# A change to a kernel

A Trainium2 kernel in Tile. Each change is traced through the code before it is run; then its result is given, and at the end why.

## The inputs

From the reference program:

~~~python
D_MODEL = 1024
BATCH = 1
SEQ = 512
DEPTH = 2
HEAD_DIM = 64
N_HEADS = D_MODEL // HEAD_DIM
MIX_WIDTH = N_HEADS * HEAD_DIM
NSA_HEADS = N_HEADS // 2
NSA_KV = 2
NSA_GROUP = NSA_HEADS // NSA_KV
FOX_HEADS = N_HEADS // 4
SB_HEADS = N_HEADS - NSA_HEADS - FOX_HEADS
ROPE_DIM = HEAD_DIM // 4
ROPE_THETA = 500000.0
CMP_LEN = 32
CMP_STRIDE = 16
CMP_HIDDEN = 2 * HEAD_DIM
SEL_LEN = 64
SEL_TOPN = 16
WINDOW = 512
FORCE_SCORE = 1.0e4
Q_BLOCK = 128
SEL_Q_BLOCK = 64
N_GROUPS = 4
EXPERTS_PER_GROUP = 8
N_EXPERTS = N_GROUPS * EXPERTS_PER_GROUP
EXPERT_TOPK = 2
D_EXPERT = D_MODEL // 2
MOE_CHUNK = 256
EPS = 1e-6
NEG = -1e30
KV_W = NSA_KV * HEAD_DIM
IN_SIZES = (NSA_HEADS * HEAD_DIM, KV_W, KV_W, KV_W, KV_W, KV_W, KV_W, NSA_HEADS * 3,
            FOX_HEADS * HEAD_DIM, FOX_HEADS * HEAD_DIM, FOX_HEADS * HEAD_DIM, FOX_HEADS,
            SB_HEADS * HEAD_DIM, SB_HEADS * HEAD_DIM, SB_HEADS * HEAD_DIM)
D_IN = sum(IN_SIZES)
_drawn_inputs = setup_inputs
def setup_inputs(seed: int = 0) -> dict:
    key = jax.random.key(seed)
    ks = jax.random.split(key, 24)
    L, D = DEPTH, D_MODEL
    def nrm(k, shape, s):
        return s * jax.random.normal(k, shape, jnp.float32)
    return {
        'x': nrm(ks[0], (BATCH, SEQ, D), 1.0),
        'c': nrm(ks[1], (BATCH, D), 1.0),
        'norm1_g': 1.0 + nrm(ks[2], (L, D), 0.02),
        'norm2_g': 1.0 + nrm(ks[3], (L, D), 0.02),
        'ada_w': nrm(ks[4], (L, D, 6 * D), 0.5 * D ** -0.5),
        'ada_b': nrm(ks[5], (L, 6 * D), 0.02),
        'w_in': nrm(ks[6], (L, D, D_IN), D ** -0.5),
        'b_forget': 2.0 + nrm(ks[7], (L, FOX_HEADS), 0.1),
        'cmp_pos_k': nrm(ks[8], (L, CMP_LEN, HEAD_DIM), 0.1),
        'cmp_w1_k': nrm(ks[9], (L, CMP_LEN * HEAD_DIM, CMP_HIDDEN), (CMP_LEN * HEAD_DIM) ** -0.5),
        'cmp_w2_k': nrm(ks[10], (L, CMP_HIDDEN, HEAD_DIM), CMP_HIDDEN ** -0.5),
        'cmp_pos_v': nrm(ks[11], (L, CMP_LEN, HEAD_DIM), 0.1),
        'cmp_w1_v': nrm(ks[12], (L, CMP_LEN * HEAD_DIM, CMP_HIDDEN), (CMP_LEN * HEAD_DIM) ** -0.5),
        'cmp_w2_v': nrm(ks[13], (L, CMP_HIDDEN, HEAD_DIM), CMP_HIDDEN ** -0.5),
        'out_norm_g': 1.0 + nrm(ks[14], (L, MIX_WIDTH), 0.02),
        'w_out': nrm(ks[15], (L, MIX_WIDTH, D), MIX_WIDTH ** -0.5),
        'router_group_w': nrm(ks[16], (L, D, N_GROUPS), D ** -0.5),
        'router_group_b': nrm(ks[17], (L, N_GROUPS), 0.01),
        'router_expert_w': nrm(ks[18], (L, D, N_EXPERTS), D ** -0.5),
        'router_expert_b': nrm(ks[19], (L, N_EXPERTS), 0.01),
        'expert_w1': nrm(ks[20], (L, N_EXPERTS, D, D_EXPERT), D ** -0.5),
        'expert_w3': nrm(ks[21], (L, N_EXPERTS, D, D_EXPERT), D ** -0.5),
        'expert_w2': nrm(ks[22], (L, N_EXPERTS, D_EXPERT, D), D_EXPERT ** -0.5),
        'final_g': 1.0 + nrm(ks[23], (D,), 0.02),
    }
def setup_inputs(seed=0):
    import zlib
    import numpy as np
    out = dict(_drawn_inputs(seed))
    spreads = {}
    factors = {'norm1_g': 4.274,
     'norm2_g': 3.572,
     'b_forget': 5.503,
     'cmp_pos_k': 8.0,
     'out_norm_g': 4.489,
     'router_group_b': 8.0,
     'router_expert_b': 7.085,
     'final_g': 2.903}
    for name, (base, spread) in spreads.items():
        noise = np.random.default_rng([zlib.crc32(name.encode()), seed]).standard_normal(out[name].shape)
        drawn = base * np.exp(spread * noise) if base else spread * noise
        out[name] = __import__('jax').numpy.asarray(drawn.astype(out[name].dtype))
    for name, factor in factors.items():
        out[name] = (out[name] * factor).astype(out[name].dtype)
    return out
~~~

## The kernel

This version passes the check below. Parts that the changes do not touch are left out, as marked.

~~~python
import math
from contextlib import ExitStack
import numpy as np
import concourse.bass as bass
import concourse.tile as tile
from concourse import mybir
from concourse.bass import ds
F32 = mybir.dt.float32
F32R = mybir.dt.float32r
BF = mybir.dt.bfloat16
I32 = mybir.dt.int32
AF = mybir.ActivationFunctionType
OP = mybir.AluOpType
AX = mybir.AxisListType.X
PSUM = bass.MemoryType.PSUM
D, S, L = 1024, 512, 2
NE, DE = 32, 512
EPS = 1e-6
NEG = -1e30
NK = D // 128
NT = S // 128
THETA = 500000.0
LOG_EXP = "natural_log_exp_and_others"
C_ID, C_SEL, C_PM, C_VALID, C_ONE, C_IOTA, C_I16, C_TOK, C_PART, CF_W = 0, 128, 129, 130, 131, 132, 197, 213, 217, 218
NOWHERE = 4096.0
R_COS, R_SIN, R_CCOS, R_CSIN, R_W = 0, 512, 1024, 1088, 1152
# ... lines 27 to 29 left out
MOD = {"sh1": 0, "sc1": 1, "g1": 2, "sh2": 3, "sc2": 4, "g2": 5}
def constants():
# ... lines 32 to 36 left out
    def tables(pos):
        ang = pos.astype(np.float32)[None, :] * inv[d % 8].astype(np.float32)[:, None]
        c, s = np.cos(ang), np.sin(ang)
        c[d >= 16] = 1.0
        s[d < 8] *= -1
        s[d >= 16] = 0.0
        return c, s
    tab = np.zeros((128, R_W), np.float32)
    tab[:, R_COS:R_COS + 512], tab[:, R_SIN:R_SIN + 512] = tables(np.arange(512))
    end = np.tile(np.arange(32) * 16 + 31, 2)
# ... lines 47 to 74 left out
HELD = 2
FREED = "r0 r2 r1 r5 t0 t1 r4 r3"
PT_K = 0, 1024, 1792, 2304
PT_W = 2560
BUFS = {"L": 10, "B": 4, "v": 1, "W": 8, "P": 4, "o": 6, "us": 4}
ROT = [i ^ 8 if i < 16 else i for i in range(32)]
ORDER = (
# ... lines 82 to 84 left out
UNITS = ("sb", "nsa", "fox")
LAST = (3, 2, 1, 0)
XTP = "pj"
MIX = "tab W o P us sm ss v cp cpt ada_s PT PTs"
class K:
    def __init__(self, ctx, tc, a, taps=None, layers=(0, 1), moe=True):
# ... lines 91 to 93 left out
        self.P = ctx.enter_context(tc.tile_pool(name="persist", bufs=1))
        self.R = ctx.enter_context(tc.tile_pool(name="rows", bufs=1, space=bass.MemoryType.DRAM))
        self.free = ["ring"] * RING
        self.ring = ctx.enter_context(tc.tile_pool(name="ring", bufs=RING))
        self.tiles, self.todo = {}, []
# ... lines 99 to 120 left out
    def loads(self, l):
        st = [s for s in self.steps(l) if s != ("lead", 1)]
        if ("lead", 0) in st:
            st.remove(("lead", 0))
            st.insert(4, ("v", 2))
        return st
# ... lines 127 to 170 left out
    def pump(self):
        wait = False
        for x in list(self.todo):
            key, src, shape = x
# ... lines 175 to 178 left out
            if slot is None:
                if own:
                    return
                wait = True
            elif own or not wait:
                self.todo.remove(x)
                self.free.remove(slot)
                self.load(slot, key, src, shape)
    def load(self, slot, key, src, shape):
        x = self.slot(slot, shape, "ring_" + "_".join(map(str, key)))
        load = self.nc.sync.dma_start(out=x, in_=src)
        if self.stay:
            self.tc.keep_in_program_order(load)
        self.tiles[key] = x, slot
        return load
    def early(self, behind=None):
        slots = FREED.split()
# ... lines 196 to 203 left out
        for s in slots:
            i = next(i for i, x in enumerate(self.todo) if (x[0] == once[s] if s in once else x[0] not in once.values()))
            load = self.load(s, *self.todo.pop(i))
            if behind is not None:
                self.tc.add_manual_dep(load.ins, behind.ins.name, mybir.DependencyInfo(
                    mybir.DependencyClass.Sync, mybir.DependencyReason.DATA), reason="behind the first tokens")
        self.stay = False
    def slot(self, slot, shape, name):
        pool, n = {"ring": (self.ring, RING), "B": (self.P, BUFS["B"])}.get(slot) or ((self.T if slot[0] == "t" else self.M), 1)
        return pool.tile(shape, F32, name=name, tag=slot, bufs=n)
    def get(self, *key):
        if key not in self.tiles:
            self.pump()
        return self.tiles[key][0]
    def done(self, *key):
        slot = self.tiles.pop(key)[1]
        if slot[0] != "t":
            self.free.append(slot)
        self.pump()
    def tap(self, name, ap):
        if name in self.taps:
            self.nc.sync.dma_start(out=self.taps[name], in_=ap)
    def ev(self, out, in_):
        self.flip ^= 1
        if self.flip:
            self.nc.scalar.copy(out, in_)
        else:
            self.nc.vector.tensor_copy(out, in_)
    def split(self, hi, lo, x, he=None, le=None):
        (he or self.nc.scalar.copy)(hi, x)
        (le or self.nc.vector).tensor_sub(lo, x, hi)
    def t4(self, tag, shape, dt, name):
        return (self.P if tag == "L" else self.M).tile(shape, dt, name=name, tag=tag, bufs=BUFS[tag])
    def bank(self, name="bank"):
        if self.nb == 8:
            tag = "up" if name == "up" else "b"
        else:
            tag = "T" if name in ("T", "Sc", "hn", "lg", "cmp_p", "cmp_q", "cmp_r") else "pj"
        return self.ps.tile([128, 512], F32, name=name, tag=tag, bufs={"b": 6, "up": 2, "T": 2, "pj": 2}[tag])
    def banks2(self, name):
        return self.ps.tile([128, 2, 512], F32, name=name, tag="S", bufs=2)
    def run(self):
# ... lines 246 to 248 left out
        self.cT = P.tile([128, NK], F32, name="cT")
        nc.gpsimd.dma_start(out=self.cT, in_=a["c"])
        self.x = P.tile([128, NT, D], F32, name="x")
        self.cf = P.tile([128, CF_W], F32, name="cf")
# ... lines 253 to 256 left out
        self.sa = P.tile([128, L, A_W], F32, name="sa")
        nc.gpsimd.dma_start(out=self.sa, in_=a["sa"])
        self.consts()
        self.mods = {l: P.tile([128, 32], F32, name=f"mods{l}") for l in self.layers}
        for l in self.layers:
            self.layer = l
            with ExitStack() as c:
                self.M = c.enter_context(self.tc.tile_pool(name=f"mix{l}", bufs=1, reuse_waits="tile"))
                self.ps = c.enter_context(self.tc.tile_pool(name=f"mps{l}", bufs=1, space=PSUM, reuse_waits="tile"))
                self.nb = 4
                self.mixer()
            if self.moe_on:
                with ExitStack() as c:
                    self.M = c.enter_context(self.tc.tile_pool(name=f"moe{l}", bufs=1, reuse_waits="tile"))
                    self.ps = c.enter_context(self.tc.tile_pool(name=f"eps{l}", bufs=1, space=PSUM, reuse_waits="tile"))
# ... lines 272 to 275 left out
    def consts(self):
        nc, P, a = self.nc, self.P, self.a
        self.ones_bf = P.tile([128, 128], BF, name="ones_bf")
        nc.vector.memset(self.ones_bf, 1.0)
        self.ident = self.cf[:, C_ID:C_ID + 128]
        self.eps = P.tile([128, 1], F32, name="eps")
        nc.vector.memset(self.eps, EPS)
        e = P.tile([128, NK], F32, name="silu_e")
        nc.scalar.activation(e, self.cT, AF.Exp, scale=-1.0)
        nc.vector.tensor_scalar_add(e, e, 1.0)
        nc.vector.reciprocal(e, e)
        nc.vector.tensor_mul(self.cT, self.cT, e)
    def late(self):
        nc, P, a = self.nc, self.P, self.a
        load = lambda out, in_: self.tc.keep_in_program_order(nc.sync.dma_start(out=out, in_=in_))
        self.cbf = P.tile([128, B_BLK], BF, name="cbf")
        self.cr = P.tile([128, CB_W - B_BLK], F32R, name="cr")
        for o, out in ((0, self.cbf), (B_BLK, self.cr)):
            w = out.shape[1]
            cb = self.t4("L", [128, w], F32, "cb")
            load(cb, a["cb"][:, o:o + w])
            nc.vector.tensor_copy(out, cb)
        self.smalls(self.layer, load)
        self.rows(self.layer, load)
    def rows(self, l, load=None):
        self.gr = self.P.tile([128, 512], F32, name="gr", tag="gr", bufs=1)
        for i in range(4):
            (load or self.nc.gpsimd.dma_start)(out=self.gr[32 * i:32 * i + 1, :], in_=self.a["adag"][l, i:i + 1, :])
    def smalls(self, l, load=None):
        load = load or self.nc.gpsimd.dma_start
        load(out=self.tab, in_=self.a["tab"])
        load(out=self.sm, in_=self.a["sm"][l])
    def ada(self, l, nm, c, how):
        nc = self.nc
        self.ada_flush()
        s = self.M.tile([128, 512], F32, name="ada_s", tag="ada_s", bufs=1)
# ... lines 312 to 342 left out
    def ada_flush(self):
        if self.pend:
            for f in self.bits:
                f()
            self.bits = []
            self.ada_sum(*self.pend)
            self.pend = None
# ... lines 350 to 370 left out
    def gate_rows(self, l, g, out):
        for c in range(2):
            i = 32 * ({"g1": 0, "g2": 2}[g] + c)
            p = self.bank("gb_p")
            self.nc.tensor.matmul(p, self.cf[i:i + 1, C_SEL:C_SEL + 1].to_broadcast([1, 128]), self.gr[i:i + 1, :], start=True, stop=True,
                                  tile_position=(i, 0))
            if g == "g1":
                self.ev(out[:, 512 * c:512 * c + 512], p)
            else:
                for b in range(2):
                    self.nc.scalar.copy(out[64 * b:64 * b + 64, b ^ c, :], p[64 * b:64 * b + 64, :])
    def rstd(self, t, junk, table=False):
        nc = self.nc
        ss = self.M.tile([128, 2], F32, name="ss", bufs=4)
        nc.scalar.activation(junk, self.x[:, t, :], AF.Square, accum_out=ss[:, 0:1])
        if table:
            self.tc.keep_in_program_order(nc.scalar.preload_act_table_set(LOG_EXP))
        nc.scalar.activation(ss[:, 1:2], ss[:, 0:1], AF.Ln, scale=1.0 / D, bias=self.eps)
        nc.scalar.activation(ss[:, 1:2], ss[:, 1:2], AF.Exp, scale=-0.5)
        return ss[:, 1:2]
    def add_to_x(self, p, t, c):
        x = self.x[:, t, 512 * c:512 * c + 512]
        self.nc.vector.tensor_add(x, x, p)
    def mixer(self):
# ... lines 395 to 399 left out
        for tag in MIX.split():
            if tag == "tab":
                self.tab = self.M.tile([128, R_W], F32, name="tab")
            elif tag == "sm":
                self.sm = self.M.tile([128, SM_W], F32, name="sm")
            else:
                n, b = {"cp": (128, 2), "cpt": (512, 1), "PTs": (PT_W, 1), "W": (512, BUFS["W"]), "P": (D, BUFS["P"]),
                        "v": (D, 1), "o": (512, BUFS["o"]), "us": (512, BUFS["us"]), "ss": (2, 4), "PT": (512, 2), "ada_s": (512, 1)}[tag]
                self.M.tile([128, n], F32, name="place", tag=tag, bufs=b)
# ... lines 409 to 435 left out
    def half(self, f):
        def go(*a):
            k = f.__name__, a
            if k not in self.halves:
                self.halves[k] = f(*a)
            next(self.halves[k], None)
        return go
    def go_on(self):
        todo, self.later = self.later, []
        for f in todo:
            f()
    def ln1(self, l):
# ... lines 448 to 451 left out
        hs = [self.P.tile([128, 2, 2, 512], F32R, name=f"h{k}", tag="B", bufs=BUFS["B"]) for k in range(NK // 2)]
# ... lines 453 to 458 left out
        def norm(pr):
            for t in (2 * pr, 2 * pr + 1):
                n1[t] = self.t4("P", [128, D], F32, "nrm")
                r = self.rstd(t, n1[t], first and t == 0)
                nc.vector.tensor_scalar_mul(n1[t], self.x[:, t, :], r)
        def turn(pr, kh):
            r = slice(256 * pr, 256 * pr + 256)
            for c in range(2):
# ... lines 467 to 472 left out
                for j, k in enumerate(ks):
                    A, B = mods[:, 8 + k:9 + k], mods[:, k:k + 1]
# ... lines 475 to 490 left out
    def us(self, shape=(128, 512), dt=F32):
        return self.M.tile(list(shape), dt, name="us", bufs=BUFS["us"])
    def split_qk(self, l, c, s, he=None, le=None):
        w = self.get("wqk", l, c)[:, s]
        parts = []
        for h in range(2):
            wh = self.t4("W", [128, 4, 128], F32R, "wh")
            wl = self.t4("W", [128, 4, 128], F32R, "wl")
            self.split(wh, wl, w[:, 4 * h:4 * h + 4, :], he=he, le=le or (self.nc.vector if l == self.layers[0] and c > 5 else self.nc.gpsimd))
            parts.append((wh, wl))
        if s:
            self.done("wqk", l, c)
        return parts
# ... lines 504 to 593 left out
    def gates(self, l):
# ... lines 595 to 603 left out
        g = M.tile([n, 512], F32, name="gT", tag="PT", bufs=2)
        nc.scalar.copy(g, p[:n, :])
        self.later.append(lambda: self.gates_end(g, n))
    def gates_end(self, g, n):
# ... lines 608 to 611 left out
        self.gp1 = M.tile([128, NT, 24], F32, name="gp1")
# ... lines 613 to 615 left out
        f, e = M.tile([4, 512], F32, name="fx", tag="PT", bufs=2), self.us((4, 512))
# ... lines 617 to 623 left out
        self.fr = self.P.tile([128, 512], F32R, name="fr", bufs=1)
# ... lines 625 to 628 left out
    def compress(self, l):
        nc, M, sm = self.nc, self.M, self.sm
        X = [self.t4("L", [128, 4, 8, 32], F32, f"X{h}") for h in range(2)]
# ... lines 632 to 648 left out
        e = M.tile([128, 128], F32, name="cmp_e", tag="cp", bufs=2)
# ... lines 650 to 655 left out
        h = M.tile([128, 128], F32, name="cmp_h", tag="cp", bufs=2)
# ... lines 657 to 666 left out
        u = M.tile([128, 64], F32, name="cmp_u")
        nc.scalar.copy(u, r[:, 0:64])
        self.cv = M.tile([128, 2, 64], F32, name="cv")
        nc.vector.tensor_copy(self.cv, r[:, 64:192].rearrange("p (g d) -> p g d", g=2))
        rot = M.tile([128, 64], F32, name="cmp_rot")
# ... lines 672 to 675 left out
        self.ck = M.tile([128, 2, 64], F32R, name="ck")
# ... lines 677 to 697 left out
    def transposed(self, p, i, o):
        pt = self.bank("T")
        n = 128 * (i + 1)
        for kt in range(i + 1):
            self.nc.tensor.transpose(pt[:, 128 * kt:128 * kt + 128], p[:, 128 * kt:128 * kt + 128], self.ident)
        self.ev(o[:, :n], pt[:, :n])
        return o
    def softmax(self, s, i, gate=None):
        nc, M = self.nc, self.M
        n = 128 * (i + 1)
        m = M.tile([128, 4], F32, name="sm_m", bufs=4)
# ... lines 709 to 720 left out
        pend, last = [], None
# ... lines 722 to 741 left out
    def turned(self, p, i, pts):
        for k in range(0, i + 1, 2):
            t = self.bank("T").rearrange("p (k b q) -> p k b q", k=2, b=2)
            ks = range(k, min(k + 2, i + 1))
            for kt in ks:
                for b in range(2):
                    self.nc.tensor.transpose(t[:, kt - k, b], p[:, b, 128 * kt:128 * kt + 128], self.ident)
            for kt in ks:
                n = 128 * (NT - kt)
                o = pts[:, PT_K[kt]:PT_K[kt] + 2 * n].rearrange("p (b q) -> p b q", b=2)
                self.ev(o[:, :, 128 * (i - kt):128 * (i - kt) + 128], t[:, kt - k])
    def summed(self, pts, v, more=None):
        o = self.bank("O")
        for kt in range(NT):
            n = 128 * (NT - kt)
            for b in range(2):
                self.nc.tensor.matmul(o[64 * b:64 * b + 64, 128 * kt:512], v(kt, b), pts[:, PT_K[kt] + n * b:PT_K[kt] + n * b + n],
                                      start=kt == 0, stop=kt == NT - 1 and more is None, skip_group_check=True,
                                      tile_position=(0, 64 * b))
        if more is not None:
            more(o)
        return o
    def stream(self):
        return self.M.tile([128, PT_W], F32, name="PTs", tag="PTs", bufs=1)
    def weighted(self, s, p, i, v, pts):
        pts = [self.transposed(p[:, b, :], i, pts[b]) for b in range(2)]
        for kt in range(i + 1):
            for b in range(2):
                self.nc.tensor.matmul(s[64 * b:64 * b + 64, 0, 0:128], v(kt, b), pts[b][:, 128 * kt:128 * kt + 128],
                                      start=kt == 0, stop=kt == i, skip_group_check=True, tile_position=(0, 64 * b))
        return s[:, 0, 0:128]
    def nsa(self, l):
        nc, M = self.nc, self.M
        cmp, o, pts = {}, {}, {}
        def score(s, pr, i, j):
            if pr % 2 == 0 and j == 0:
                if i == 0:
                    cmp[0] = M.tile([128, 512], F32, name="cpt", tag="cpt", bufs=1)
                self.nsa_cmp(pr, i, cmp[0])
            self.scores(s, i, self.Q[pr // 2, pr % 2], self.Kt[3, j], B_CAU)
            g = 6 * pr + 1 + j
            return self.softmax(s, i, self.gp1[:, i, g:g + 4:3])
        def out(s, p, pr, i, j):
            v = lambda kt, b: self.V[0][:, kt, 128 * j + 64 * b:128 * j + 64 * b + 64]
            cs = cmp[0]
            def compressed(O, r):
                for b in range(2):
                    h = 32 * (2 * (pr % 2) + b)
                    nc.tensor.matmul(O[64 * b:64 * b + 64, :], self.cv[h:h + 32, b, :], cs[h:h + 32, r],
                                     start=False, stop=True, skip_group_check=True, tile_position=(h, 64 * b))
            if pr < 3:
                if i == 0:
# ... lines 794 to 798 left out
                def end():
                    if j == 0:
                        o[0] = self.o32()
                        nc.scalar.copy(o[0], self.summed(pt, v, lambda O: compressed(O, slice(0, 512))))
                    else:
                        nc.vector.tensor_add(o[0], o[0], self.summed(pt, v))
                        self.head_norm(o[0], pr)
                return end
            if i == LAST[0] and j == 0:
                o[0] = self.O[3] = self.o32()
                pts[0] = self.stream().rearrange("p (n q) -> p n q", q=512)
            r = slice(128 * i, 128 * i + 128)
            c = o[0][:, r]
            O = self.weighted(s, p, i, v, [pts[0][:, 2 * j + b] for b in range(2)])
# ... lines 813 to 819 left out
    def nsa_cmp(self, pr, i, out):
        nc, M = self.nc, self.M
        s = self.bank("Sc")
        for b in range(2):
            q = self.Q[pr // 2, b]
            for j, (x, y) in enumerate(((0, 0), (0, 1), (1, 0))):
                nc.tensor.matmul(s[:, 64 * b:64 * b + 64], q[:, x, 128 * i:128 * i + 128], self.ck[:, y, :],
                                 start=b == 0 and j == 0, stop=False, skip_group_check=True)
        nc.tensor.matmul(s[:, :128], self.cbf[:, B_ID:B_ID + 128],
                         self.cbf[:, None, B_CMP + 32 * i:B_CMP + 32 * i + 32].to_broadcast([128, 4, 32]),
                         start=False, stop=True, skip_group_check=True)
        s3 = s[:, :128].rearrange("p (h n) -> p h n", h=4)
        m = M.tile([128, 8], F32, name="cm", bufs=2)
        nc.vector.tensor_reduce(m[:, 0:4], s3, AX, OP.max)
        p = M.tile([128, 4, 32], F32, name="cp", bufs=2)
# ... lines 835 to 842 left out
        def end():
            t = self.bank("T")
            nc.tensor.transpose(t[:, :128], p.rearrange("p h n -> p (h n)"), self.ident)
            nc.vector.tensor_copy(out[:, 128 * i:128 * i + 128], t[:, :128])
# ... lines 847 to 849 left out
        def out(s, p, pr, i):
            if i == 0:
                pts[0] = self.stream()
            self.turned(p, i, pts[0])
            if i < NT - 1:
                return
            pt, v = pts[0], self.V[1 if c == 4 else 2]
            def end():
                o = self.o32()
                self.nc.scalar.copy(o, self.summed(pt, lambda kt, b: v[:, kt, 128 * pr + 64 * b:128 * pr + 64 * b + 64]))
                self.head_norm(o, c + pr)
            return end
        return out
    def fox(self, l):
        def score(s, pr, i):
            self.scores(s, i, self.Q[4, pr], self.Kt[5, pr], B_CAU, fox=2 * pr)
            return self.softmax(s, i)
        return self.units([(pr, i) for pr in range(2) for i in range(NT)], score, self.pair_out(4))
# ... lines 868 to 886 left out
    def o32(self):
        return self.t4("o", [128, 512], F32, "o32")
    def head_norm(self, o, pr):
        nc, M = self.nc, self.M
        sq = M.tile([128, 512], F32, name="sq", tag="PT", bufs=2)
# ... lines 892 to 894 left out
        def end():
            p = self.bank("hn")
            for j in range(2):
                nc.tensor.matmul(p, self.cr[:, 0:128], hl[:, j, :], start=j == 0, stop=j == 1)
            nc.scalar.activation(sq, p, AF.Ln, bias=self.eps)
            nc.scalar.activation(sq, sq, AF.Exp, scale=-0.5)
            g = self.sm[:, S_ON + pr:S_ON + pr + 1]
            nc.vector.scalar_tensor_tensor(o, o, g, sq, op0=OP.mult, op1=OP.mult)
            self.tap(f"o{pr}", o)
            self.O[pr] = o
# ... lines 905 to 924 left out
    def split_o(self, k):
        oh = self.t4("L", [128, 2, 512], F32R, f"oh{k}")
        self.split(oh[:, 0, :], oh[:, 1, :], self.O[k])
        return oh
    def out_proj(self, l, ks):
        oh, parts = self.ready[ks]
        for k in ks:
            if k not in oh:
                oh[k] = self.split_o(k)
        for c in range(2):
            for t in range(NT):
                self.out_tile(t, c, oh, parts)
            yield
    def wo_parts(self, w):
        x = self.t4("W", [128, 512], F32R, "woh"), self.t4("W", [128, 512], F32R, "wol")
        self.split(*x, w, le=self.nc.gpsimd)
        return x
    def tail(self, l, n):
        if n not in self.tails:
            self.tails[n] = self.tail_steps(l, n)
        next(self.tails[n], None)
    def tail_steps(self, l, n):
# ... lines 947 to 966 left out
        for c in range(2):
            p = self.bank("po")
            nc.tensor.matmul(p, o, w[:, 512 * c:512 * c + 512], start=True, stop=True)
            self.add_to_x(p, i, c)
        if self.moe_on:
            yield
# ... lines 973 to 977 left out
    def out_tile(self, t, c, oh, parts):
        nc = self.nc
        p = self.bank("po")
        for n, k in enumerate(oh):
            for i, (x, y) in enumerate(((0, 0), (1, 0), (0, 1))):
                nc.tensor.matmul(p, oh[k][:, x, 128 * t:128 * t + 128], parts[k, c][y], start=n == 0 and i == 0,
                                 stop=n == len(oh) - 1 and i == 2)
        self.add_to_x(p, t, c)
    def router(self, l):
        nc, sm, mods = self.nc, self.sm, self.mods[l]
        self.ada_flush()
        p = self.bank("rb")
        for k in range(NK):
            nc.tensor.matmul(p[:, :36], mods[:, 16 + k:17 + k].to_broadcast([128, 128]),
                             sm[:, S_WR + 36 * k:S_WR + 36 * k + 36], start=k == 0, stop=k == NK - 1)
        b = sm[:, S_RB:S_RB + 36]
        nc.vector.tensor_add(b, b, p[:, :36])
        w = sm[:, S_WR:S_WR + 288].rearrange("p (k c) -> p k c", k=NK)
        nc.vector.tensor_mul(w, w, mods[:, 24:32, None].to_broadcast([128, NK, 36]))
    def moe(self):
# ... lines 998 to 1000 left out
        self.gb = self.M.tile([128, 2, 512], F32, name="gb2")
        for tag, shape in (("F", [128, 512]), ("sil", [128, 4, 64]), ("hT", [128, 4, 64])):
            self.M.tile(shape, F32, name="place", tag=tag, bufs=2)
        with self.tc.tile_pool(name=f"two{l}", bufs=1, reuse_waits="tile") as self.T:
# ... lines 1005 to 1011 left out
        with self.tc.tile_pool(name=f"rest{l}", bufs=1, reuse_waits="tile") as self.N:
# ... lines 1013 to 1031 left out
    def moe_parts(self, l, n):
        t = LAST[n]
        nx = self.nx.pop(t)
        self.nc.scalar.activation(nx, self.x[:, t, :], AF.Copy, scale=self.rs[t])
        self.nc.scalar.dma_start(out=self.rows_n[128 * t:128 * t + 128, :], in_=nx)
    def route_start(self):
        sc = lambda name, *shape: self.P.tile([128] + list(shape), F32, name=name)
        self.nx, self.rs = {}, {}
        self.rows_n = self.R.tile([S, D], F32, name=f"rows{self.layer}")
        self.lo = sc("lo", NT, 36)
        self.desc = sc("desc", 32)
        self.nc.vector.tensor_scalar(self.desc, self.cf[:, C_IOTA:C_IOTA + 32], -1.0, 32.0, op0=OP.mult, op1=OP.add)
        self.rg, self.rv, self.rk = sc("rg", NT), sc("rv", NT, 8), sc("rk", NT, 8)
        r4 = self.P.tile([128, 4, NT, 32], F32, name="r4", tag="fr", bufs=1)
        self.key, self.rank, self.wt, self.roh = r4[:, 0], r4[:, 1], r4[:, 2], r4[:, 3]
        self.sel = self.P.tile([128, NT, 32], BF, name="selb")
        self.cnt = sc("cnt", 32)
    def route_tile(self, t):
        nc = self.nc
# ... lines 1051 to 1065 left out
    def route(self):
        nc, M, sel = self.nc, self.M, self.sel
        sc = lambda name, *shape: M.tile([128] + list(shape), F32, name=name)
        p = self.bank("rank")
        for t in range(NT):
            us = [u for u in LAST if u <= t]
            for u in us:
                lhs = self.cbf[:, B_LT:B_LT + 128] if u == t else self.ones_bf
                nc.tensor.matmul(p[:, 32 * t:32 * t + 32], lhs, sel[:, u, :], start=t == 0, stop=u == us[-1],
                                 skip_group_check=True)
        for u in range(NT):
            nc.tensor.matmul(p[:, 128:160], self.ones_bf, sel[:, u, :], start=False, stop=u == NT - 1,
                             skip_group_check=True)
        nc.vector.scalar_tensor_tensor(self.rank, p[:, :128].rearrange("p (t e) -> p t e", t=NT), 1.0, sel,
                                       op0=OP.add, op1=OP.mult)
        nc.scalar.copy(self.cnt, p[:, 128:160])
        self.tap("rank", self.rank)
    def shares(self):
        nc = self.nc
        sc = lambda name, *shape: self.M.tile([128] + list(shape), F32, name=name)
        dg, d, e = sc("dg", NT, 4), sc("ld4", NT, 32), self.rv[:, :, 1:2]
        sg, r = sc("sg", NT, 1), sc("rr", NT, 1)
        keep = self.tc.keep_in_program_order
        keep(nc.vector.tensor_sub(dg, self.lo[:, :, :4], self.rg[:, :, None].to_broadcast([128, NT, 4])))
        keep(nc.vector.tensor_sub(e, e, self.rv[:, :, 0:1]))
        nc.scalar.activation(dg, dg, AF.Exp)
        nc.scalar.activation(e, e, AF.Exp)
# ... lines 1093 to 1101 left out
    def places(self):
        nc = self.nc
        q = self.bank("rankT")
        for t in range(NT):
            nc.tensor.transpose(q[0:32, 128 * t:128 * t + 128], self.rank[:, t, :], self.ident)
        self.rankT = self.N.tile([32, 512], F32R, name="rankT")
        nc.vector.tensor_copy(self.rankT, q[0:32, :])
    def chunks(self):
        nc, N, cf, cnt = self.nc, self.N, self.cf, self.cnt
        sc = lambda name, *shape: N.tile([128] + list(shape), F32, name=name)
        thr = sc("thr", 7)
        nc.vector.tensor_scalar_mul(thr, cf[:, C_IOTA + 1:C_IOTA + 8], 64.0)
        gt = N.tile([128, 32, 7], F32, name="gt", tag="us", bufs=BUFS["us"])
        nc.vector.tensor_tensor(gt, cnt[:, :, None].to_broadcast([128, 32, 7]), thr[:, None, :].to_broadcast([128, 32, 7]),
                                op=OP.is_gt)
        ex = sc("ex", 32)
        nc.vector.tensor_reduce(ex, gt, AX, OP.add)
        end = sc("end", 32)
        one = sc("one", 32)
        nc.vector.memset(one, 1.0)
        nc.vector.tensor_tensor_scan(end, one, ex, 0.0, OP.mult, OP.add)
        le = N.tile([128, 16, 32], F32, name="le", tag="us", bufs=BUFS["us"])
        i16 = cf[:, C_I16:C_I16 + 16]
        nc.vector.tensor_tensor(le, end[:, None, :].to_broadcast([128, 16, 32]), i16[:, :, None].to_broadcast([128, 16, 32]),
                                op=OP.is_le)
        ce, cs = sc("ce", 16), sc("cs", 16)
        nc.vector.tensor_reduce(ce, le, AX, OP.add)
        nc.vector.tensor_mul(le, le, ex[:, None, :].to_broadcast([128, 16, 32]))
        nc.vector.tensor_reduce(cs, le, AX, OP.add)
        nc.vector.tensor_sub(cs, i16, cs)
        self.cbase = sc("cbase", 16)
        nc.vector.tensor_scalar(self.cbase, cs, 64.0, 65.0, op0=OP.mult, op1=OP.add)
        nc.vector.tensor_scalar_min(ce, ce, 31.0)
        self.ci = N.tile([128, 17], I32, name="ci")
        nc.vector.tensor_copy(self.ci[:, 0:16], ce)
        nc.vector.tensor_copy(self.ci[:, 16:17], end[:, 31:32])
    def experts(self, l):
        nc, M = self.nc, self.M
        mods = self.mods[l][:, 16:32]
        G, XE, U, F, H, Y, ST = {}, {}, {}, {}, {}, {}, {}
        XR = [self.t4("L", [128, D], F32, f"xr{b}") for b in range(2)]
        small = self.t4("L", [128, 256], F32, "small")
        SC = small[:, 0:32]
        pieces = self.t4("L", [128, NT, 16, 8], BF, "pieces")
        index = M.tile([128, 16], I32, name="index")
# ... lines 1147 to 1150 left out
        nc.vector.tensor_copy(pieces[:, :, :, 1:2], self.cf[:, C_PART:C_PART + 1, None, None].to_broadcast([128, NT, 16, 1]))
        pe = self.tc.keep_in_program_order
        def tokens():
            wt = self.wt.rearrange("p t (e c) -> p t e c", c=2)
            rest = small[:, 128:256].rearrange("p (t e c) -> p t e c", t=NT, c=2)
            for i in range(3):
                x = pieces[:, :, :, 2 + 2 * i:4 + 2 * i]
                nc.vector.tensor_copy(x, wt if i == 0 else rest)
                if i < 2:
                    nc.vector.tensor_sub(rest, wt if i == 0 else rest, x)
        def onehot(pr):
            G[pr] = M.tile([128, NT, 2, 64], BF, name="G", tag="G", bufs=3)
            nc.vector.tensor_tensor(G[pr], self.rank[:, :, 2 * pr:2 * pr + 2, None].to_broadcast([128, NT, 2, 64]),
                                    self.cf[:, None, None, C_IOTA + 1:C_IOTA + 65].to_broadcast([128, NT, 2, 64]), op=OP.is_equal)
        def locate(pr, a=0, b=8):
            p = self.bank("wc")
            for t in LAST:
                pe(nc.tensor.matmul(p[:, a:b], G[pr][:, t].rearrange("p e s -> p (e s)"), pieces[:, t, pr, a:b],
                                    start=t == LAST[0], stop=t == LAST[-1]))
            if a == 0:
                nc.vector.tensor_scalar(index[:, pr:pr + 1], p[:, 0:1], p[:, 1:2], NOWHERE, op0=OP.add, op1=OP.add)
            if b == 8:
                for c in range(2):
                    r = slice(64 * c, 64 * c + 64)
                    nc.vector.tensor_reduce(SC[r, 2 * pr + c:2 * pr + c + 1], p[r, 2 + c:8:2], AX, OP.add)
        def gather(pr):
            return nc.gpsimd.indirect_dma_start(out=XR[pr % 2], out_offset=None, in_=self.rows_n[:, :],
                                                in_offset=bass.IndirectOffsetOnAxis(ap=index[:, pr:pr + 1], axis=0),
                                                bounds_check=S - 1, oob_is_err=False)
        def turn(pr, h):
            if h == 0:
                XE[pr] = self.t4("L", [128, NK, 128], F32, "xeT")
            p = self.bank("xg")
            for k in range(4):
                pe(nc.tensor.transpose(p[:, 128 * k:128 * k + 128], XR[pr % 2][:, 512 * h + 128 * k:512 * h + 128 * k + 128],
                                       self.ident))
            for i in range(4):
                k = 4 * h + i
                nc.scalar.activation(XE[pr][:, k, :], p[:, 128 * i:128 * i + 128], AF.Identity,
                                     scale=mods[:, 8 + k:9 + k], bias=mods[:, k:k + 1])
        def up(e):
            pr, o = divmod(e, 2)
            p = U[e] = self.bank("up")
            for h in range(4):
                w = self.get("w13", l, e, h)
                for kk in range(2):
                    k = 2 * h + kk
                    for b in range(2):
                        pe(nc.tensor.matmul(p[64 * b:64 * b + 64, :], XE[pr][:, k, 64 * o:64 * o + 64], w[:, b if o else 1 - b, kk, :],
                                            start=k == 0, stop=k == 7, skip_group_check=True, tile_position=(0, 64 * b)))
                self.done("w13", l, e, h)
            if e == 0:
# ... lines 1203 to 1205 left out
            F[e] = M.tile([128, 512], F32, name="F", tag="F", bufs=2)
            nc.scalar.activation(F[e], p, AF.Copy, scale=SC[:, e:e + 1])
        def act(e):
            p = self.bank("fT")
            for f in range(4):
                pe(nc.tensor.transpose(p[:, 128 * f:128 * f + 128], F[e][:, 128 * f:128 * f + 128], self.ident))
            p3 = p.rearrange("p (f s) -> p f s", f=4)
            s = M.tile([128, 4, 64], F32, name="sil", tag="sil", bufs=2)
            a, b = (0, 64) if e % 2 else (64, 0)
            nc.scalar.activation(s, p3[:, :, a:a + 64], AF.Silu)
            H[e] = M.tile([128, 4, 64], F32, name="hT", tag="hT", bufs=2)
            nc.vector.tensor_mul(H[e], s, p3[:, :, b:b + 64])
        def down(e, then=None):
            p = self.bank("down")
            pr, o = divmod(e, 2)
            if o == 0:
                Y[pr] = [self.t4("L", [128, 2, 512], F32R, nm) for nm in ("Yh", "Yl")]
            for f in range(4):
                w = self.get("w2", l, e, f // 2)
                for b in range(2):
                    c = b ^ o
                    pe(nc.tensor.matmul(p[64 * b:64 * b + 64, :], H[e][:, f, :], w[:, f % 2, 512 * c:512 * c + 512],
                                        start=f == 0, stop=f == 3, skip_group_check=True, tile_position=(0, 64 * b)))
                if f % 2:
                    self.done("w2", l, e, f // 2)
                if f == 0 and then is not None:
                    act(then)
            return p
        def down_out(e, p):
            pr, o = divmod(e, 2)
            y = self.N.tile([128, 512], F32, name="us", bufs=BUFS["us"])
            nc.vector.tensor_mul(y, p, self.gb[:, o, :])
            for b in range(2):
                r, c = slice(64 * b, 64 * b + 64), b ^ o
                self.split(Y[pr][0][r, c, :], Y[pr][1][r, c, :], y[r, :])
        def places(pr, c):
            p = self.bank("sb")
            o = B_E32 - B_BLK + 32 * c + 2 * pr
            w = self.N.tile([32, 2, 64], F32R, name="rsel", bufs=2)
            nc.vector.tensor_copy(w, self.cr[0:32, o:o + 2, None].to_broadcast([32, 2, 64]))
            pe(nc.tensor.matmul(p, w.rearrange("p a b -> p (a b)"), self.rankT, start=True, stop=True))
            s = self.N.tile([128, 512], F32R, name="S", bufs=4)
            nc.vector.tensor_scalar(s, p, self.cf[:, C_PM:C_PM + 1], None, op0=OP.is_equal)
            ST[pr, c] = s
        def scatter(pr, tiles):
            for t in tiles:
                for c in range(2):
                    p = self.bank("sc")
                    for j in range(2):
                        pe(nc.tensor.matmul(p, ST[pr, c][:, 128 * t:128 * t + 128], Y[pr][j][:, c, :], start=j == 0, stop=j == 1))
                    self.add_to_x(p, t, c)
        self.limit = True
        for pr in range(3):
            onehot(pr)
            locate(pr, 0, 2)
            if pr < 2:
                first = gather(pr)
            if pr == 0:
                self.early(first)
        self.shares()
        tokens()
        turn(0, 0)
        turn(0, 1)
        gather(2)
        for e in range(NE):
            pr, o = divmod(e, 2)
            up(e)
            if pr < 15:
                turn(pr + 1, o)
                if o and pr < 13:
                    gather(pr + 3)
            if o == 0 and pr < 13:
                locate(pr + 3)
                if pr < 12:
                    onehot(pr + 4)
            if e > 1:
                places((e - 2) // 2, o)
            if e == 0:
                act(0)
                continue
            p = down(e - 1, e)
            if e == 1:
                yield
                self.places()
            if e == 3:
                self.chunks()
            if e > 2:
                scatter((e - 3) // 2 if o else (e - 4) // 2, (0, 1) if o else (2, 3))
            down_out(e - 1, p)
        p = down(NE - 1)
        scatter(14, (2, 3))
        down_out(NE - 1, p)
        places(15, 0)
        places(15, 1)
        self.overflow(l)
        z = self.N.tile([128, 1], F32, name="z")
        nc.scalar.copy(z, self.x[:, 0, 0:1])
        self.tc.keep_in_program_order(nc.scalar.preload_act_table_set(LOG_EXP))
        scatter(NE // 2 - 1, range(NT))
        self.limit = False
        self.tap("x2", self.x)
    def overflow(self, l):
        nc, M, a = self.nc, self.M, self.a
        mods = self.mods[l][:, 16:32]
        n = nc.values_load(self.ci[0:1, 16:17], min_val=0, max_val=15)
        with self.tc.For_i(0, n, 1) as i:
            e = nc.values_load(self.ci[0:1, ds(i, 1)], engines=[mybir.EngineType.SP, mybir.EngineType.DVE],
                               min_val=0, max_val=31)
            r = M.tile([128, NT, 2], F32, name="ov_r")
            nc.vector.tensor_scalar(r[:, :, 0:1], self.rank[:, :, ds(e, 1)], self.cbase[:, ds(i, 1)], None, op0=OP.subtract)
            nc.vector.tensor_copy(r[:, :, 1:2], self.wt[:, :, ds(e, 1)])
            G = self.t4("L", [128, NT, 2, 64], F32, "ov_G")
            rows = [self.t4("L", [128, D], F32, "ov_n") for _ in range(NT)]
            for t in range(NT):
# ... lines 1320 to 1322 left out
                                        self.cf[:, None, C_IOTA:C_IOTA + 64].to_broadcast([128, 2, 64]), op=OP.is_equal)
            p = self.bank("wc")
            for t in range(NT):
                nc.tensor.matmul(p[64:128, 0:1], G[:, t, 0, :], r[:, t, 1:2], start=t == 0, stop=t == NT - 1,
                                 tile_position=(0, 64))
            sc = M.tile([128, 4], F32, name="wsc", bufs=2)
            nc.vector.memset(sc[0:64, 0:1], 1.0)
            nc.vector.tensor_copy(sc[64:128, 0:1], p[64:128, 0:1])
            xe = M.tile([128, NK, 64], F32, name="ov_x", tag="F", bufs=2)
            for k in range(NK):
                p = self.bank("xg")
                for t in range(NT):
                    nc.tensor.matmul(p[:, 0:64], rows[t][:, 128 * k:128 * k + 128], G[:, t, 0, :],
                                     start=t == 0, stop=t == NT - 1)
                nc.scalar.activation(xe[:, k, :], p[:, 0:64], AF.Identity, scale=mods[:, 8 + k:9 + k], bias=mods[:, k:k + 1])
            p = self.bank("up")
            for h in range(4):
                w = self.slot(f"r{h}", [128, 2, 2, 512], "ov_w")
                nc.sync.dma_start(out=w, in_=a["expert_w13"][l][ds(e, 1), h].rearrange("o p b k n -> p (o b) k n"))
                for b in range(2):
                    for kk in range(2):
                        k = 2 * h + kk
                        nc.tensor.matmul(p[64 * b:64 * b + 64, :], xe[:, k, :], w[:, b, kk, :], start=k == 0, stop=k == 7,
                                         skip_group_check=True, tile_position=(0, 64 * b))
            f = M.tile([128, 512], F32, name="F", bufs=2)
            nc.scalar.activation(f, p, AF.Copy, scale=sc[:, 0:1])
            p = self.bank("fT")
            for k in range(4):
                nc.tensor.transpose(p[:, 128 * k:128 * k + 128], f[:, 128 * k:128 * k + 128], self.ident)
            p3 = p.rearrange("p (f s) -> p f s", f=4)
            s = M.tile([128, 4, 64], F32, name="sil", bufs=2)
            nc.scalar.activation(s, p3[:, :, 0:64], AF.Silu)
            hT = M.tile([128, 4, 64], F32, name="hT", bufs=2)
            nc.vector.tensor_mul(hT, s, p3[:, :, 64:128])
            p = self.bank("down")
            for k in range(4):
                if k % 2 == 0:
                    w = self.slot(f"r{4 + k // 2}", [128, 2, D], "ov_w")
                    nc.sync.dma_start(out=w, in_=a["expert_w2"][l][ds(e, 1), k // 2].rearrange("o p k n -> p (o k) n"))
                for b in range(2):
                    nc.tensor.matmul(p[64 * b:64 * b + 64, :], hT[:, k, :], w[:, k % 2, 512 * b:512 * b + 512],
                                     start=k == 0, stop=k == 3, skip_group_check=True, tile_position=(0, 64 * b))
            y = M.tile([128, 512], F32, name="ov_y", tag="F", bufs=2)
            nc.vector.tensor_mul(y, p, self.gb[:, 0, :])
            p = self.bank("ST")
            for t in range(NT):
                nc.tensor.transpose(p[:, 128 * t:128 * t + 128], G[:, t].rearrange("p a s -> p (a s)"), self.ident)
            st = self.N.tile([128, 512], F32, name="ov_st", tag="us", bufs=BUFS["us"])
            nc.vector.tensor_copy(st, p)
            for t in range(NT):
                for c in range(2):
                    r = slice(64 * c, 64 * c + 64)
                    p = self.bank("sc")
                    nc.tensor.matmul(p, st[r, 128 * t:128 * t + 128], y[r, :], start=True, stop=True, tile_position=(64 * c, 0))
                    self.add_to_x(p, t, c)
    def final(self):
        nc = self.nc
        with self.tc.tile_pool(name="fin", bufs=1, reuse_waits="tile") as self.M:
            fg = self.M.tile([128, D], F32, name="fg")
            nc.gpsimd.dma_start(out=fg, in_=self.a["fg"])
            for t in range(NT):
                o = self.M.tile([128, D], F32, name="fo", bufs=4)
                r = self.rstd(t, o)
                for c in range(2):
                    h = slice(512 * c, 512 * c + 512)
                    nc.vector.scalar_tensor_tensor(o[:, h], self.x[:, t, h], r, fg[:, h], op0=OP.mult, op1=OP.mult)
                    nc.sync.dma_start(out=self.a["out"][128 * t:128 * t + 128, h], in_=o[:, h])
def layout(i):
    g = {k: np.asarray(v) for k, v in i.items()}
    cf, tab, cb = constants()
    r = {"x": g["x"].reshape(S, D), "c": np.ascontiguousarray(g["c"].reshape(NK, 128).T), "cf": cf, "tab": tab, "cb": cb}
    r["expert_w2"] = np.ascontiguousarray(g["expert_w2"].reshape(L, NE, 2, 2, 128, D).transpose(0, 1, 2, 4, 3, 5))
    for n in ("cmp_w1_k", "cmp_w1_v"):
        r[n] = np.ascontiguousarray(g[n].reshape(L, 16, 128, 128).transpose(0, 2, 1, 3))
    r["ada_w"] = np.ascontiguousarray(g["ada_w"].reshape(L, 2, 4, 128, 12, 512).transpose(0, 4, 1, 3, 2, 5))
    w13 = np.stack([g["expert_w1"], g["expert_w3"]], axis=2).reshape(L, NE, 2, 4, 2, 128, DE)
    r["expert_w13"] = np.ascontiguousarray(w13.transpose(0, 1, 3, 5, 2, 4, 6))
    w = g["w_in"].reshape(L, NK, 128, -1)
# ... lines 1401 to 1406 left out
    on = np.concatenate([pairs(g["out_norm_g"][:, :512], 1), g["out_norm_g"][:, 512:]], axis=1)
# ... lines 1408 to 1415 left out
    bf[:, 0:4, 0] = g["b_forget"]
    pe = lambda v: v.reshape(L, 16, 128).transpose(0, 2, 1)
    wr = np.concatenate([g["router_group_w"], g["router_expert_w"]], axis=-1)
    ab = g["ada_b"].reshape(L, 6, 1024)
    r["sm"] = np.ascontiguousarray(np.concatenate([
        col(on),
        rep(g["router_group_b"]), rep(g["router_expert_b"]), bf,
        pe(g["cmp_pos_k"]), pe(g["cmp_pos_v"]),
        wr.reshape(L, 8, 128, 36).transpose(0, 2, 1, 3).reshape(L, 128, 288),
        g["cmp_w2_k"], g["cmp_w2_k"], g["cmp_w2_v"], wx], axis=-1))
# ... lines 1426 to 1429 left out
    r["fg"] = np.ascontiguousarray(np.broadcast_to(g["final_g"][None], (128, D)))
    assert r["sm"].shape[-1] == SM_W and r["sa"].shape[-1] == A_W
    return r
def kernel(**inputs):
    import concourse.bacc as bacc
    from concourse.bass_utils import run_bass_kernel_spmd
    nc = bacc.Bacc("TRN2", target_bir_lowering=False, num_devices=1)
    arrays, args = {}, {}
    for name, v in layout(inputs).items():
        arrays["in_" + name] = v
        args[name] = nc.dram_tensor("in_" + name, v.shape, F32, kind="ExternalInput").ap()
    args["out"] = nc.dram_tensor("out_x", (S, D), F32, kind="ExternalOutput").ap()
# ... lines 1442 to 1446 left out
~~~

## The check

Each version is built for the chip and then run in the instruction-level simulator with its race detector on. The run must end, and the outputs must be finite and agree with the reference within bounds. A version can fail by a data race, a semaphore race, a deadlock, NaN or inf, wrong values, a read of memory that it has not written, or a refusal by the build. The simulator fills memory that was never written with NaN and refuses most reads of bytes that still belong to an earlier tile. Tile gives a tile its slot at its first write; tiles of one tag take their slots in the order in which the code first writes them, while other ready work may be reordered; a deadlock over slots is found when the kernel is built. The race detector takes semaphore waits and drains, with what follows from them, as order. Queue order serves between TensorE's matmuls and transposes, except in the row-tile case below; on another engine it does not order a compute instruction's write after an earlier compute instruction's read, whatever the distance. It also counts as data races, when nothing orders them, two engines on one PSUM bank and 32-partition quadrant, reads included; two matmuls from different row tiles of one tiling mode into one bank and quadrant; and two Pool instructions in which different Q7 cores both read or both write the same 16 partitions, the cores being counted from each operand's start partition. A wait on an engine's compute instruction covers its earlier compute instructions. Most reads of SBUF or PSUM bytes last written under another tensor's name are refused, padding included.

## Change 1, to the kernel above

~~~diff
--- before.py
+++ after.py
@@ -1247,13 +1247,17 @@
             s = self.N.tile([128, 512], F32R, name="S", bufs=4)
             nc.vector.tensor_scalar(s, p, self.cf[:, C_PM:C_PM + 1], None, op0=OP.is_equal)
             ST[pr, c] = s
-        def scatter(pr, tiles):
+        def scatter(pr, tiles, keep=False, into=None):
+            ps = {}
             for t in tiles:
                 for c in range(2):
-                    p = self.bank("sc")
+                    p = ps[t, c] = into[t, c] if into else self.bank("sc")
                     for j in range(2):
-                        pe(nc.tensor.matmul(p, ST[pr, c][:, 128 * t:128 * t + 128], Y[pr][j][:, c, :], start=j == 0, stop=j == 1))
-                    self.add_to_x(p, t, c)
+                        pe(nc.tensor.matmul(p, ST[pr, c][:, 128 * t:128 * t + 128], Y[pr][j][:, c, :],
+                                            start=j == 0 and not into, stop=j == 1 and not keep, skip_group_check=True))
+                    if not keep:
+                        self.add_to_x(p, t, c)
+            return ps
         self.limit = True
         for pr in range(3):
             onehot(pr)
@@ -1280,6 +1284,9 @@
                     onehot(pr + 4)
             if e > 1:
                 places((e - 2) // 2, o)
+            if e == NE - 1:
+                places(15, 0)
+                places(15, 1)
             if e == 0:
                 act(0)
                 continue
@@ -1289,19 +1296,18 @@
                 self.places()
             if e == 3:
                 self.chunks()
-            if e > 2:
+            if 2 < e < NE - 1:
                 scatter((e - 3) // 2 if o else (e - 4) // 2, (0, 1) if o else (2, 3))
             down_out(e - 1, p)
-        p = down(NE - 1)
-        scatter(14, (2, 3))
-        down_out(NE - 1, p)
-        places(15, 0)
-        places(15, 1)
+        down_out(NE - 1, down(NE - 1))
+        scatter(14, (0, 1))
+        open_ = scatter(14, (2, 3), keep=True)
         self.overflow(l)
         z = self.N.tile([128, 1], F32, name="z")
         nc.scalar.copy(z, self.x[:, 0, 0:1])
         self.tc.keep_in_program_order(nc.scalar.preload_act_table_set(LOG_EXP))
-        scatter(NE // 2 - 1, range(NT))
+        scatter(NE // 2 - 1, (0, 1))
+        scatter(NE // 2 - 1, (2, 3), into=open_)
         self.limit = False
         self.tap("x2", self.x)
     def overflow(self, l):
~~~

### Trace

1. The hunks in order.
- `scatter` gains `keep` and `into`, returns a dict of PSUM tiles, conditions `start`/`stop`, and passes `skip_group_check=True`. It touches tag "b" banks (6 slots).
- At `e == NE - 1`, `places(15, 0)` and `places(15, 1)` are issued. They touch tag "b", `rsel` (2) and `S` (4).
- The loop's scatter is limited to `2 < e < NE - 1`.
- The tail becomes down/down_out 31, `scatter(14, (0, 1))`, and `scatter(14, (2, 3), keep=True)` before `overflow`. After it come 15 on tiles 0, 1 and 15 on tiles 2, 3 into the open banks.

2. Is every (pair, tile) scattered exactly once? e=3 gives pair 0 tiles (0,1), and e=4 gives pair 0 tiles (2,3). A middle trip, e=16, gives (16-4)//2=6 tiles (2,3). e=29 gives pair 13 (0,1), and e=30 gives pair 13 (2,3). e=31 formerly gave pair 14 (0,1), which `scatter(14, (0, 1))` now supplies. Pair 14 (2,3) goes into the open banks and pair 15 (2,3) into the same banks, with one `add_to_x` for both. Pair 15 (0,1) has its own banks. The count is complete and nothing is added twice.

3. `places` at e=31 and the `S` slots. At e=30 `places(14,0)` runs, and at e=31 `places(14,1)` followed by the two for pair 15. The live tiles are ST[14,0], ST[14,1], ST[15,0] and ST[15,1], which is four against `bufs=4`. Does pair 15 need a slot that only later work frees? It needs the slots of ST[13,0] and ST[13,1], last read by `scatter(13, (2, 3))` at e=30. Those matmuls come earlier in the kept TensorE order and need Y[13] from down_out(26) and down_out(27), long issued. No cycle forms; the count is exactly full but sufficient. Inputs: `self.rankT` was written at e=1 and `self.cr` holds constants. Column `B_E32 - B_BLK + 32c + 30` is the one pair 15 always used.

4. `rsel`, two slots, three uses at e=31. The third writer waits for the matmul of `places(14,1)` to read the first, and that matmul is issued before it. TensorE then has three "sb" banks, the down(30) bank, and the fT bank of act(31), which is five of six. Each sb bank is freed by its own `tensor_scalar`, which depends only on its matmul and step 3's slots. The banks of scatter 13 are freed by VectorE adds that depend on nothing later.

5. Tag "L" across the moved scatter. Y[15] is now first written before any read of Y[14] by scatter. Live at most: XR 2, small 1, pieces 1, XE[15] 1, Y[14] 2, Y[15] 2, which makes 9 of 10. Y[13] ended at e=30. Before `overflow` Y[14] is finished by both scatters, leaving Y[15]; `overflow` asks for ov_G plus four ov_n, five tiles. That is enough, as XR, small, pieces and XE have had their last reads by then.

6. Operand readiness in the tail. `down_out(NE - 1, down(NE - 1))` evaluates `down` first. H[31] comes from act(31) inside `down(30, 31)`. Y[15] has halves from down_out(30) at e=31 and down_out(31). With o=0, b=0 writes rows 0-63 of c=0 and b=1 rows 64-127 of c=1; o=1 fills the other two quarters. All of Y[15] is written before scatter 15, under its own name.

7. The four open banks: `scatter(14, (2, 3), keep=True)` creates tiles for (2,0), (2,1), (3,0), (3,1), each held until its `add_to_x` after `overflow`. Tag "b" then has 6-4=2 slots for `overflow`. If slots went strictly round-robin, its third "b" tile would need the slot of an open bank, freed only after the loop, and the build would deadlock. Does anything settle that? Tag "L" does: XR, `small` and `pieces` are written early and read through many pairs, while XE and Y take three new slots per pair from the same ten. A fixed rotation could not hold XR until turn(15) at e=29. Slots therefore come from those free, and two remain usable.

8. Do two slots suffice inside `overflow`? Its "b" tiles are wc, eight xg, fT, down, ST, eight sc; "up" has its own tag. wc is freed by the copy into `sc[64:128]`. Each xg is freed by one ScalarE activation into `xe`. fT is freed by Silu and the multiply. Down is freed by the multiply into `y`, needing only `self.gb`. ST is freed by the copy to `st`. Each sc needs `st` and `y`, both already in SBUF once down and ST are freed, and is freed by its add. Every tile is freed by work that needs no later "b" tile, so one slot would do. The left-out lines of `overflow` sit in the gather loop before wc and show no bank in the print.

9. Row tiles in reused banks. The sc matmuls use `tile_position=(64 * c, 0)`, so with two banks a bank may pass from row tile 0 to row tile 64. Is that a TensorE conflict? A new tile takes a slot only after the old tile's accessors, including the VectorE `add_to_x`, which itself waited for the earlier matmul. The order goes through VectorE, not merely through the queue. The same holds for `scatter(15, (0, 1))`, four tiles through two slots.

10. Accumulation in the open banks. The first matmul for each has j=0, `into` None, so `start=True`; j=1 has `start=False, stop=False`. Later, `start=j == 0 and not into` is False for both j, since `into` is a non-empty dict. The Trainium skill's PSUM page says a matmul without `first_mm` adds where the bit is set, and that `first_mm` clears its own 2 KiB bank only. [128,512] F32 fills one bank, and all four quadrants and 512 columns were written by the first matmul, so all bits are set. The loop's `start=True` matmuls land in the other two "b" banks or in "up". No group clears these bits. The `stop` flag has no hardware effect by that page, and the added `skip_group_check=True` covers the group bookkeeping.

11. Collisions on the open banks. Between the two groups no engine reads or writes them. The final VectorE add reads the tile after the last j=1 matmul, a dependency on that tile. Both scatter groups use the full array, so no differing row tiles arise.

12. `x` ordering. In `overflow`, `add_to_x` updates x for all tiles; afterwards tiles 2 and 3 get pair 14 plus 15 in one add. Addition order differs only in rounding. `z` reads `x[:, 0, 0:1]`, which depends on the adds to tile 0, as issued. The adds of scatter 15 on tile 0 write after that ScalarE read, a write-after-read that Tile tracks on x. The tap follows all adds.

13. Legality. No new shape, dtype or engine appears; the matmuls keep F32R operands and 512 columns. PSUM stays at 6+2 banks and SBUF does not grow. Lines after `experts` in `moe` are left out, but the open tiles are closed before it returns.

14. Weighing: no fault was found. The riskiest access is the accumulation into `open_` across the dynamic loop, with only two "b" slots left inside. It closes by the free-slot behaviour that the "L" tag requires, by each overflow bank being freed on its own, and by `start=j == 0 and not into`. The remaining doubt is how the builder treats a PSUM tile held open across `For_i`. The forecast is that the version passes.

Verdict before the run: it passes the check (chance of passing: 83 in 100).

### Result

The version deadlocked.

~~~text
DeadlockException: Deadlock detected!
Tile fr_8052 (needed by I-8053, InstMemset from kernel.py::625) is waiting for a slot of tag 'fr' (without tag= or offset=, a tile's tag is its name) of pool 'persist' (bufs=1); all of that tag's slots are held by r4_3763.
Tile wc_7206 (needed by I-7167, BassTileLoopBlock from kernel.py::1317) is waiting for a slot of tag 'b' of pool 'eps0' (bufs=6); only 4 of that tag's slots are held (by sc_7141, sc_7144, sc_7147, sc_7150), but this control-flow block can't start until as many are free as its body uses.
If the tiles on a line above must be live at the same time, raise bufs= for their tag or give some of them another tag.
  line 1448, in kernel: with tile.TileContext(nc) as tc, ExitStack() as ctx:
~~~

## Trying a fix

The `wc_7206` line says that the block at line 1317, the `For_i` of `overflow`, cannot start. Four of the six slots of tag `b` are held, by `sc_7141`, `sc_7144`, `sc_7147` and `sc_7150`, and the block wants as many free as its body uses. The four are the banks of `scatter(14, (2, 3), keep=True)`: two tiles times two column halves. Their closing adds stand after the loop and update the same parts of `x` as the adds in its body, so neither can go first. Step 8 counted slots freed one by one inside the body, but the block claims its slots at entry, and 6 - 4 = 2 are too few. The `fr_8052` line likely follows: `r4_3763` holds `self.rank` and `self.wt`, which the blocked loop reads. `open_` set this off. A repair must close the banks before the loop. Adding pair 15 to them there keeps the joint accumulation, and PSUM has no bank to raise `bufs` with. No other printed bank stays open over `For_i`.

~~~diff
--- before.py
+++ after.py
@@ -1303,4 +1303,5 @@
         scatter(14, (0, 1))
         open_ = scatter(14, (2, 3), keep=True)
+        scatter(NE // 2 - 1, (2, 3), into=open_)
         self.overflow(l)
         z = self.N.tile([128, 1], F32, name="z")
@@ -1308,5 +1309,4 @@
         self.tc.keep_in_program_order(nc.scalar.preload_act_table_set(LOG_EXP))
         scatter(NE // 2 - 1, (0, 1))
-        scatter(NE // 2 - 1, (2, 3), into=open_)
         self.limit = False
         self.tap("x2", self.x)
~~~

All four open banks get their last matmul and their add before `overflow`, so the loop finds all six `b` slots obtainable, as in the passing version. `Y[15]` and both `ST` tiles of pair 15 are complete by then. Tag `L` still holds only the two `Y[15]` tiles over the loop, leaving eight for its five. Only the order of additions into `x` changes. What remains is a fault that the deadlock hid, perhaps in the four full `S` slots; the count speaks against it. Chance of passing: 90 in 100.

The patched version passed the check.

The run confirms that closing the four banks before `overflow` removes the deadlock, and that no second fault shows in the check; the patched version was not run on a chip. The patch cures the fault: nothing that the loop block needs is held by work behind it. It keeps the joint accumulation and the early `places(15, ...)`. It gives up one part of the change: pair 15's scatter of tiles 2 and 3 no longer comes after `overflow`. The sentence "A repair must close the banks before the loop" is too strict: opening them only after the loop would also keep them from being held over it, though that version was not run.

## Why change 1 failed

The deciding rule comes from the message: "this control-flow block can't start until as many are free as its body uses". Two slots were too few; the exact demand is not printed. Before the change every scatter ended in `add_to_x` ahead of `self.overflow(l)`, or began after it, so each bank there could be freed without waiting for anything behind the loop.

On a chip. The build stops while the instructions are being ordered, so no program exists and nothing reaches a chip.

The trace in hindsight. Step 7 found the right place, the four banks open across `overflow`, and its count of held slots agrees with the message. It then concluded "two remain usable". Step 8 made the decisive error: "Every tile is freed by work that needs no later "b" tile, so one slot would do." That treated the body as straight-line code, which takes slots one tile at a time. Step 14 named the doubt about a tile held open across `For_i`, yet nothing tested it.

The printed code showed the danger: twenty "b" tiles in the body, among them eight `xg` and eight `sc`, inside `with self.tc.For_i(0, n, 1)`. Step 5 did make the count for tag "L": Y[15] stays held there, which leaves 8 of 10 for the five tiles that the body asks for. Step 8 did not make it for tag "b". The patched version lets that count come out as it did before the change.

To carry over. When a change keeps an SBUF or PSUM tile live across a Tile control-flow block such as `For_i`, and the body uses the same tag but not that tile, count the slots of that tag that can be free before the block starts against what the whole body uses, at most all of the tag's slots (here twenty tiles on six slots); tiles freed one after another inside the body do not reduce that claim to one slot.
